# A change to a kernel

A Trainium2 kernel in raw Bass. Each change is traced through the code before it is run; then its result is given, and at the end why.

## The inputs

From the reference program:

~~~python
D_MODEL = 1024
BATCH = 1
SEQ = 256
DEPTH = 4
GRID_W = 64
CTX_LEN = 256
N_MIXERS = 3
Q_BLOCK = 128
ROPE_THETA = 10000.0
EPS = 1e-6
NEG_INF = -1e30
CONV_WIDTH = 3
N_MOD = 6
A_HEADS = 8
A_KV_HEADS = 2
A_HEAD_DIM = D_MODEL // A_HEADS
FILTER_BANDS = 16
FILTER_EMB_DIM = 1 + 2 * FILTER_BANDS
FILTER_WIDTH = 64
FILTER_SIN_FREQ = 1.0
DECAY_TARGET = 1e-2
DECAY_FAST_PCT = 0.3
DECAY_SLOW_PCT = 1.5
C_HEADS = 16
C_KV_HEADS = 2
C_HEAD_DIM = D_MODEL // C_HEADS
WINDOW = 128
D_FF = 2816
N_A = (DEPTH + 2) // 3
N_B = (DEPTH + 1) // 3
N_C = DEPTH // 3
kernel_name = "hybrid_interleaved_dit_ctx_prefix"
_drawn_inputs = setup_inputs
def setup_inputs(seed: int = 0) -> dict:
    key = jax.random.key(seed)
    ks = iter(jax.random.split(key, 40))
    def nrm(shape, scale=1.0):
        return jax.random.normal(next(ks), shape, jnp.float32) * scale
    d = D_MODEL
    a_cols = (A_HEADS + 2 * A_KV_HEADS) * A_HEAD_DIM
    c_cols = (C_HEADS + 2 * C_KV_HEADS) * C_HEAD_DIM
    return {
        'x': nrm((BATCH, SEQ, d)),
        'c': nrm((BATCH, d)),
        'ctx': nrm((BATCH, CTX_LEN, d)),
        'c_ctx': nrm((d,)),
        'mod_w': nrm((DEPTH, d, N_MOD * d), d ** -0.5),
        'mod_b': nrm((DEPTH, N_MOD * d), 0.02),
        'norm_g': 1.0 + nrm((DEPTH, 4, d), 0.05),
        'ffn_w_up': nrm((DEPTH, d, 2 * D_FF), d ** -0.5),
        'ffn_conv_w': nrm((DEPTH, CONV_WIDTH, D_FF), CONV_WIDTH ** -0.5),
        'ffn_conv_b': nrm((DEPTH, D_FF), 0.02),
        'ffn_w_down': nrm((DEPTH, D_FF, d), D_FF ** -0.5),
        'a_w_qkv': nrm((N_A, d, a_cols), d ** -0.5),
        'a_q_gain': 1.0 + nrm((N_A, A_HEAD_DIM), 0.05),
        'a_k_gain': 1.0 + nrm((N_A, A_HEAD_DIM), 0.05),
        'a_w_out': nrm((N_A, A_HEADS * A_HEAD_DIM, d), (A_HEADS * A_HEAD_DIM) ** -0.5),
        'b_w_in': nrm((N_B, d, 3 * d), d ** -0.5),
        'b_b_in': nrm((N_B, 3 * d), 0.02),
        'b_conv_w': nrm((N_B, CONV_WIDTH, 3 * d), CONV_WIDTH ** -0.5),
        'b_conv_b': nrm((N_B, 3 * d), 0.02),
        'b_f_w1': nrm((N_B, FILTER_EMB_DIM, FILTER_WIDTH), FILTER_EMB_DIM ** -0.5),
        'b_f_b1': nrm((N_B, FILTER_WIDTH), 0.1),
        'b_f_w2': nrm((N_B, FILTER_WIDTH, FILTER_WIDTH), FILTER_WIDTH ** -0.5),
        'b_f_b2': nrm((N_B, FILTER_WIDTH), 0.1),
        'b_f_w3': nrm((N_B, FILTER_WIDTH, FILTER_WIDTH), FILTER_WIDTH ** -0.5),
        'b_f_b3': nrm((N_B, FILTER_WIDTH), 0.1),
        'b_f_w4': nrm((N_B, FILTER_WIDTH, 2 * d), FILTER_WIDTH ** -0.5),
        'b_skip': nrm((N_B, d)),
        'b_w_out': nrm((N_B, d, d), d ** -0.5),
        'b_b_out': nrm((N_B, d), 0.02),
        'c_w_qkv': nrm((N_C, d, c_cols), d ** -0.5),
        'c_b_qkv': nrm((N_C, c_cols), 0.02),
        'c_sink': nrm((N_C, C_HEADS)),
        'c_w_out': nrm((N_C, C_HEADS * C_HEAD_DIM, d), (C_HEADS * C_HEAD_DIM) ** -0.5),
        'c_b_out': nrm((N_C, d), 0.02),
    }
def setup_inputs(seed=0):
    import zlib
    import numpy as np
    out = dict(_drawn_inputs(seed))
    spreads = {}
    factors = {'ffn_conv_b': 4.547,
     'a_q_gain': 4.871,
     'a_k_gain': 4.345,
     'b_b_in': 3.776,
     'b_conv_b': 4.085,
     'b_b_out': 23.629,
     'c_b_qkv': 4.864,
     'c_sink': 8.0,
     'c_b_out': 4.963}
    for name, (base, spread) in spreads.items():
        noise = np.random.default_rng([zlib.crc32(name.encode()), seed]).standard_normal(out[name].shape)
        drawn = base * np.exp(spread * noise) if base else spread * noise
        out[name] = jnp.asarray(drawn.astype(out[name].dtype))
    for name, factor in factors.items():
        out[name] = (out[name] * factor).astype(out[name].dtype)
    return out
~~~

## The kernel

This version passes the check below. Parts that the changes do not touch are left out, as marked.

~~~python
import math
from contextlib import ExitStack
import numpy as np
import concourse.bass as bass
from concourse import mybir
F32 = mybir.dt.float32
F32R = mybir.dt.float32r
ALU = mybir.AluOpType
ACT = mybir.ActivationFunctionType
AX = mybir.AxisListType
P = 128
D = 1024
KT = D // P
SEQ = 256
CTX = 256
TOK = SEQ + CTX
DEPTH = 4
# ... lines 18 to 29 left out
KIND = [i % 3 for i in range(DEPTH)]
# ... lines 31 to 42 left out
for _i in range(DEPTH):
    _k, _j = KIND[_i], _i // 3
# ... lines 45 to 138 left out
def build(nc, a, out):
    es = ExitStack()
    with es:
        def sem(name):
            return es.enter_context(nc.semaphore(name))
# ... lines 144 to 168 left out
        SQ_AT = cur[0]
        SQ = place("squares", [P, 2, TOK])
        RD = place("inv_sum", [P, 8, P], at=SQ_AT)
# ... lines 172 to 176 left out
        ident_t = place("ident", [P, P + 3])
# ... lines 178 to 189 left out
        small = place("small", [P, 6, 5, 2])
        q_scale = place("q_scale", [P, 2, 4 * A_HEADS])
        sinkb = place("sink", [P, C_HEADS])
        eps = place("eps", [P, 1])
        ident = ident_t[:, 0:P]
# ... lines 195 to 225 left out
                            ("x1v_tok", [P, 2, 2, 512], None), ("idft", [P, 4, SEQ], None))
        MG = [place(f"mod_unit{s}", [P, KT, TW], at=U_AT + 8 * D * s) for s in range(4)]
        MG += region(*((f"mod_unit{s}", [P, KT, TW], 8 * D * (s - 4)) for s in range(4, 8)))
        MG += region(*((f"mod_unit{s}", [P, KT, TW], 4 * (20 * TOK + ROPE_COLS) + 8 * D * (s - 8)) for s in range(8, 11)))
        FA = place("f_act", [P, 2, SEQ], at=SQ_AT)
        FT = place("f_arg", [P, 2, SEQ], at=SQ_AT + 8 * SEQ)
        VC = place("v_conv", [P, 2, TOK], at=MA_AT)
        cosT, sinT = RC[:, 0:SEQ], RC[:, SEQ:2 * SEQ]
        def rope_mat(m):
            return RC[:, 2 * SEQ + m * P:2 * SEQ + (m + 1) * P]
        maskT = RC[:, 2 * SEQ + 5 * P:ROPE_COLS].rearrange("p (b k) -> p b k", b=2)
        lo4 = es.enter_context(nc.psum_tensor("lo4", [P, 4, 512], F32))
        stat = es.enter_context(nc.psum_tensor("stat", [P, 512], F32))
        modp = es.enter_context(nc.psum_tensor("modp", [P, 512], F32))
        hi2 = es.enter_context(nc.psum_tensor("hi2", [P, 2, 512], F32))
        bank = [lo4[:, 0, :], lo4[:, 1, :], lo4[:, 2, :], lo4[:, 3, :], stat[:, :], modp[:, :], hi2[:, 0, :], hi2[:, 1, :]]
        raw_in = [sem("raw_in0"), sem("raw_in1"), sem("raw_in2")]
        hi_ready, lo_ready, tile_done = sem("hi_ready"), sem("lo_ready"), sem("tile_done")
        mod_in = [sem("mod_in0"), sem("mod_in1")]
        mod_step, mod_reduced, mod_final = sem("mod_step"), sem("mod_reduced"), sem("mod_final")
        mod_rows, mod_cols = sem("mod_rows"), sem("mod_cols")
        rows_in, rows_clear, const_in, x_in, tab_in = (sem("rows_in"), sem("rows_clear"), sem("const_in"),
                                                       sem("x_in"), sem("tab_in"))
        start_in = sem("start_in")
        consts_set, par_turned, par_ready, silu_ready = (sem("consts_set"), sem("par_turned"), sem("par_ready"),
                                                         sem("silu_ready"))
        x_done, x_biased, x_sq, x_base, x_root, x_t = (sem("x_done"), sem("x_biased"), sem("x_sq"), sem("x_base"),
                                                       sem("x_root"), sem("x_t"))
        h_added, h_sq, h_rooted, diag_ready = sem("h_added"), sem("h_sq"), sem("h_rooted"), sem("diag_ready")
        u_turned, u_diff = sem("u_turned"), sem("u_diff")
        gr_turned, gr_rows, gs_out, g_in, b_in = (sem("gr_turned"), sem("gr_rows"), sem("gs_out"), sem("g_in"),
                                                  sem("b_in"))
        c_in = sem("c_in")
        uh_ready, u_ready = sem("uh_ready"), sem("u_ready")
        group_in = [sem(f"group_in{g}") for g in range(len(MG))]
        group_done, group_rows, group_cols = sem("group_done"), sem("group_rows"), sem("group_cols")
        tap0, tap1, conv_done, silu_done = sem("tap0"), sem("tap1"), sem("conv_done"), sem("silu_done")
        mf_ready, mh_ready, ml_ready = sem("mf_ready"), sem("mh_ready"), sem("ml_ready")
        out_stored = sem("out_stored")
# ... lines 265 to 272 stand in the diff
        f_mm, f_arg, f_sin, f_h, f_spec, f_sev = (sem("f_mm"), sem("f_arg"), sem("f_sin"), sem("f_h"), sem("f_spec"),
                                                  sem("f_sev"))
        c_turned, c_vt_act, c_vt_dve, c_fwd, c_prod, c_y = (sem("c_turned"), sem("c_vt_act"), sem("c_vt_dve"),
                                                            sem("c_fwd"), sem("c_prod"), sem("c_y"))
        c_inv, c_skip, c_gated, c_hi, c_lo = sem("c_inv"), sem("c_skip"), sem("c_gated"), sem("c_hi"), sem("c_lo")
        dve_chain = sem("dve_chain")
        NL = [TOK if i < DEPTH - 1 else SEQ for i in range(DEPTH)]
        def col(name, r, n=1):
            return par[:, ROW0[name] + r:ROW0[name] + r + n]
        ATT = [i for i in range(DEPTH) if KIND[i] != 1]
        EV = {i: 12 if KIND[i] == 0 else 10 for i in ATT}
        HEADS = {i: A_HEADS if KIND[i] == 0 else C_HEADS for i in ATT}
        KINDS = {i: 3 if NL[i] == TOK else 2 for i in ATT}
        STEP = {i: 1 if KIND[i] == 0 else 2 for i in ATT}
        HALVES = {i: [(g * STEP[i] + e, t) for g in range(HEADS[i] // STEP[i]) for t in range(KINDS[i])
                      for e in range(STEP[i])] for i in ATT}
        NH = {i: len(HALVES[i]) for i in ATT}
        ND = {i: [sum(1 if t < 2 else 2 for h, t in HALVES[i][:x]) for x in range(NH[i] + 1)] for i in ATT}
        GROUPS = {i: HEADS[i] // STEP[i] for i in ATT}
        VCH = {i: 2 if KIND[i] == 0 else 1 for i in ATT}
        def ahead(per, i):
            return sum(per[j] for j in ATT if j < i)
        def turns_ahead(i):
            return 10 * len([j for j in ATT if j < i])
        def norms_ahead(i):
            return 3 * len([j for j in ATT if j < i and KIND[j] == 0])
        PAIRS = []
        for i in range(DEPTH):
            PAIRS += [("in", i, t) for t in range(12 if KIND[i] == 1 else 6)]
            PAIRS += [("up", i, t) for t in range(FM)]
        PAIR0 = {(ph, i): q for q, (ph, i, t) in enumerate(PAIRS) if t == 0}
        def released(q):
            ph, i, t = PAIRS[q]
            if ph == "in" and KIND[i] != 1:
                return q_evac, ahead(EV, i) + sum(len(cs) for cs in CH[i][:t + 1])
            if ph == "in":
                return z_evac, 2 * t + 2
            return (conv_done, i * FM + t + 2) if t % 2 == 0 else (mf_ready, i * FM + t + 1)
        def s_bank(x):
# ... lines 312 to 318 left out
        def evacuated(i, r):
            c = r if KIND[i] == 0 or r < 8 else 8
            order = [x for cs in CH[i] for x in cs]
            return ahead(EV, i) + order.index(c) + 1
        def roped(i, h):
            q, k = (h, 8 + 4 * h // A_HEADS // 2) if KIND[i] == 0 else (h // 2, 8 + 2 * h // C_HEADS)
            return turns_ahead(i) + max(TURNS[i].index(q), TURNS[i].index(k)) + 1
# ... lines 326 to 342 left out
        def has_bias(k):
            return k % 2 == 0 and KIND[k // 2] > 0
# ... lines 345 to 358 left out
        def gates(k, v):
            if k % 2 == 0:
                return (GH if KIND[k // 2] == 1 else GA)[:, v, :, :]
# ... lines 362 to 372 left out
        for i in range(DEPTH - 1):
            for ph, counts in (("out", [2]), ("up", [0] * 3 + [2 if t in range(5, FM, 2) else 1 for t in range(3, FM)]),
                               ("down", [2] * 9)):
                for t, m in enumerate(counts):
# ... lines 377 to 445 left out
        def _(pe):
            mm = nc.tensor.matmul
            def reduce_mod(k):
# ... lines 449 to 452 left out
                if u == 0:
                    pe.wait_ge(mod_final, layer + 1)
                    pe.wait_ge(gr_rows, layer)
# ... lines 456 to 462 left out
            def turn_mod(layer):
                pe.wait_ge(mod_rows, layer)
                nc.tensor.transpose(modp[:, P:2 * P], MT, ident).then_inc(mod_cols, 1)
            def turn_gates(i):
                pe.wait_ge(mod_final, i + 2)
                nc.tensor.transpose(modp[0:4 * KT, 2 * P:3 * P], gate[:, :, :, :].rearrange("p v j c -> p (v j c)"),
                                    ident).then_inc(gr_turned, 1)
# ... lines 470 to 490 left out
            def tile(n, q, N, hi, lo, first, last, kt0=0, arrive=None, s0=0, done=True, after=None, free=()):
# ... lines 492 to 495 left out
                for x in free:
# ... lines 497 to 500 left out
                for k in range(nr):
                    if arrive:
                        arrive(kt0 + k)
                    for m in range(w // P):
# ... lines 505 to 509 left out
                        ins = mm(o, l3[:, k, c], x, start=False, stop=(last and k == nr - 1))
# ... lines 511 to 518 left out
                if done:
                    ins.then_inc(tile_done, 1)
                    for x in END.get(n, []):
                        reduce_mod(x)
            def first_tiles(n, q, sub, widths):
# ... lines 524 to 530 left out
                for v in range(V):
                    ts = [t for t in range(2) if v * SEQ < widths[t]]
                    for t in ts:
                            late = v == 0 and V > 1 and t == 1
                            tile(n + t, q + t, (v + 1) * SEQ, UH, UL, True, True, s0=v * SEQ,
                                 free=evacuated_out(t) if v == 0 else (),
                                 arrive=(lambda k, v=v: pe.wait_ge(*u_part(sub, v, k))) if t == ts[0] else None,
# ... lines 538 to 559 left out
            def x_phase(k, X, Y, arrive, free):
# ... lines 561 to 568 left out
                def enter(h, b):
                    if h == 0:
                        for x in free(b):
# ... lines 572 to 575 left out
                def finished(h, b, ins):
                    if b < NB - 1:
                        ins.then_inc(x_done, 1)
                for t in range(2 * nt - 2):
# ... lines 580 to 582 left out
                    if k % 2 == 0 and tt == 1:
                        for j in range(nr):
                            arrive(kt + j)
                            for b in range(NB):
                                ins = step(n, h, b, j, kt, False, j == nr - 1)
                                if j == nr - 1:
                                    finished(h, b, ins)
# ... lines 590 to 592 left out
                    else:
                        for b in range(NB):
                            if tt == 0:
                                enter(h, b)
                            for j in range(nr):
                                if h == 0 and b == 0:
                                    arrive(kt + j)
                                ins = step(n, h, b, j, kt, tt == 0 and j == 0, tt == nt - 1 and j == nr - 1)
                            if tt == nt - 1:
                                finished(h, b, ins)
# ... lines 603 to 605 left out
                    ins.then_inc(tile_done, 1)
# ... lines 607 to 609 left out
                for b in range(NB):
                    if nt == 2:
                        enter(1, b)
                    for x in range(2):
# ... lines 614 to 616 left out
                        for j in range(nr):
                            ins = step(n + x, 1, b, j, kt, nt == 2 and x + j == 0, x == 1 and j == nr - 1)
                        if b == NB - 1:
                            ins.then_inc(tile_done, 1)
                    finished(1, b, ins)
# ... lines 622 to 632 left out
            for t in range(NPAR):
                last = nc.tensor.transpose(bank[6 + t // 4][:, (t % 4) * P:(t % 4 + 1) * P], PR[:, t, :], ident)
# ... lines 635 to 642 left out
            def turn_q(i, j):
                r = TURNS[i][j]
                g = turns_ahead(i) + j
                if j >= 2:
                    pe.wait_ge(q_roped, g - 1)
                if j == 0 and i > 0:
                    pe.wait_ge(gr_rows, i + 1)
# ... lines 650 to 652 left out
                if KIND[i] == 0:
# ... lines 654 to 669 left out
            def turn_v(i, j):
                pe.wait_ge(q_evac, ahead(EV, i) + EV[i])
                src = QK[:, EV[i] - VCH[i] + j, :]
                for t in range(4):
                    last = nc.tensor.transpose(o_bank(i, j)[:, t * P:(t + 1) * P], src[:, t * P:(t + 1) * P], ident)
                last.then_inc(v_turned, 1)
            def scores(i, xs):
                A, G, part = KIND[i] == 0, ahead(NH, i), HEADS[i] // 2
                subs = 1 if HALVES[i][xs[0]][1] < 2 else 2
                for x in xs:
                    h, t = HALVES[i][x]
                    pe.wait_ge(q_roped, roped(i, h))
                    if x >= 4:
                        pe.wait_ge(s_exp, G + x - 3)
                    elif x < 2:
                        pe.wait_ge(q_roped, turns_ahead(i) + 9 + x)
                    elif x == 2 and A:
                        pe.wait_ge(q_root, norms_ahead(i) + 3)
                    elif x == 3 and i == 0:
                        turn_gates(0)
                        pe.wait_ge(gr_rows, 1)
                for b in range(subs):
                    for x in xs:
                        h, t = HALVES[i][x]
# ... lines 694 to 698 left out
                        if t < 2:
                            ins = mm(s_bank(x), q[:, t * P:(t + 1) * P], k, start=True, stop=True)
                        else:
                            ins = mm(s_bank(x)[:, b * CTX:(b + 1) * CTX], q[:, SEQ + b * P:SEQ + (b + 1) * P],
                                     k[:, SEQ:TOK], start=True, stop=True)
                        if b == subs - 1:
                            ins.then_inc(s_ready, 1)
            def attention(i, issued):
                G, A = ahead(NH, i), KIND[i] == 0
                KN, W = KINDS[i], STEP[i]
                part = HEADS[i] // 2
                def turn(x):
                    h, t = HALVES[i][x]
                    pe.wait_ge(s_norm, G + x + 1)
                    if x >= 2:
                        pe.wait_ge(p_evac, G + x - 1)
# ... lines 715 to 717 left out
                    for kt in range(4 if t < 2 else 2):
                        for b in range(1 if t < 2 else 2):
                            at = kt * (1 if t < 2 else 2) + b
                            src = kt * P if t < 2 else (CTX if A else CTX + 4) * b + kt * P
                            last = mm(t_bank(i, x)[:, at * P:(at + 1) * P], p[:, src:src + P], RD[:, (ND[i][x] + b) % 8, :],
                                      start=True, stop=True)
                    last.then_inc(p_turned, 1)
                def pv(g, piece):
                    heads = range(W * g, W * g + W)
                    s = slice(SEQ, TOK) if piece == 2 else slice(0, SEQ)
                    if piece == 0:
                        if g == 0:
                            pe.wait_ge(v_ready, ahead(VCH, i) + VCH[i])
                            pe.wait_ge(*released(PAIR0["in", i] + 5))
                        if g >= 2:
                            pe.wait_ge(ao_lo, ahead(GROUPS, i) + g - 1)
                    pe.wait_ge(p_evac, G + W * (KN * g + max(2, piece + 1)))
# ... lines 735 to 750 left out
                for s in range(NH[i] // W):
                    for x in range(W * s, W * s + W):
                        turn(x)
                    while issued < min(NH[i], W * (s + 1) + 4):
# ... lines 755 to 760 left out
            def filter_stage(t):
                if t < 3:
                    if t == 0:
                        pe.wait_ge(tab_in, TAB_AT[1])
                        pe.wait_ge(gr_rows, 2)
# ... lines 766 to 793 left out
            def long_conv():
                def turn(w):
# ... lines 796 to 801 left out
                    for tt in range(2):
                        for c in range(4):
                            last = nc.tensor.transpose(bank[4 + tt][:, c * P:(c + 1) * P],
                                                       XV[:, 4 * hf + c, st * SEQ + tt * P:st * SEQ + (tt + 1) * P], ident)
# ... lines 806 to 839 left out
            for i in range(DEPTH):
                N = NL[i]
                n0, q0 = FIRST["in", i], PAIR0["in", i]
                if KIND[i] == 1:
# ... lines 844 to 851 left out
                    free = lambda b: ((c_prod, 32),)
                else:
                    first_tiles(n0, q0, 2 * i, (N, TOK))
                    issued = 0 if KIND[i] == 2 else 3 if i == 0 else 4
# ... lines 856 to 870 left out
                    attention(i, issued)
                    arrive = lambda k, G=ahead(GROUPS, i): pe.wait_ge(ao_lo, G + k + 1)
                    free = lambda b, i=i: ((p_evac, ahead(NH, i) + NH[i]),) if b < 2 else ((ao_lo, ahead(GROUPS, i) + GROUPS[i] - 3 + b),)
                x_phase(2 * i, UH, UL, arrive, free)
# ... lines 875 to 881 left out
        def _(act):
# ... lines 883 to 889 left out
            def o_square(k, h, b):
                i = k // 2
                if has_bias(k):
                    act.wait_ge(x_biased, x_count(k, h, b) - 2 * sum(XN[j] for j in range(k) if j % 2 or not KIND[j // 2]))
# ... lines 894 to 926 left out
            def gate_rows(i):
                act.wait_ge(gr_turned, i + 1)
                f(GR[0:4 * KT, :], modp[0:4 * KT, 2 * P:3 * P], ACT.Copy).then_inc(gr_rows, 1)
# ... lines 930 to 979 left out
            def exps(i, x):
                G, A = ahead(NH, i), KIND[i] == 0
                h, t = HALVES[i][x]
                sl = small[:, x % 6, :, :]
                p = PB[:, x % 6, :]
                act.wait_ge(s_max, G + x + 1)
                if not A:
                    act.wait_ge(sink_set, x + 1)
                if x >= 6:
                    act.wait_ge(p_turned, G + x - 5)
                if t < 2:
# ... lines 991 to 994 left out
                    last = f(dst, src, ACT.Exp, scale=sc, bias=sl[:, 1, 0:1], accum_out=sl[:, 2, 0:1])
                else:
                    for b in range(2):
# ... lines 998 to 1003 left out
                        last = f(dst, src, ACT.Exp, scale=sc, bias=sl[:, 1, b:b + 1], accum_out=sl[:, 2, b:b + 1])
                last.then_inc(s_exp, 1)
            def attention_in(i):
                n0, q0, A = FIRST["in", i], PAIR0["in", i], KIND[i] == 0
                def q_norm(r):
                    act.wait_ge(q_turned, turns_ahead(i) + TURNS[i].index(r) + 1)
                    if r == 7:
                        nb = NL[i] // P
                        f(q_scale[:, 0, :].rearrange("p (h b) -> p h b", b=4)[:, :, 0:nb],
                          bank[4][:, 0:4 * A_HEADS].rearrange("p (h b) -> p h b", b=4)[:, :, 0:nb], ACT.Sqrt,
# ... lines 1014 to 1017 left out
                def evac(t):
                    b0 = 2 * ((q0 + t) % 2)
                    for m, c in enumerate(CH[i][t]):
                        if A and c < 10:
# ... lines 1022 to 1024 left out
                            if j >= 4:
                                act.wait_ge(q_turned, turns_ahead(i) + j - 3)
# ... lines 1027 to 1047 left out
                for j in range(VCH[i]):
                    act.wait_ge(v_turned, ahead(VCH, i) + j + 1)
# ... lines 1050 to 1053 left out
            def attention(i):
                G, GG = ahead(NH, i), ahead(GROUPS, i)
                KN, W = KINDS[i], STEP[i]
                def evac(x):
                    h, t = HALVES[i][x]
                    act.wait_ge(p_turned, G + x + 1)
                    if h >= 4:
                        act.wait_ge(pv_done, GG + h // W - 4 // W + 1)
                    src = t_bank(i, x)
                    if t < 2:
                        dst = PT[:, h % 4, 0:2, :].rearrange("p a (c q) -> p (a c) q", c=2)[:, :, t * P:(t + 1) * P]
                        f(dst, src.rearrange("p (k q) -> p k q", k=4), ACT.Copy).then_inc(p_evac, 1)
                    else:
                        f(PT[:, h % 4, 2, :], src, ACT.Copy).then_inc(p_evac, 1)
                def o_hi(g):
                    N = NL[i]
                    act.wait_ge(pv_done, GG + g + 1)
                    f(UH[:, g, 0:N], o_bank(i, g)[:, 0:N], ACT.Copy).then_inc(ao_hi, 1)
                for s in range(NH[i] // W):
                    for x in range(W * s, W * s + W):
                        if x + 2 < NH[i]:
                            exps(i, x + 2)
                        if x == W * s and s >= KN + 2 and (s - KN - 2) % KN == 0:
                            o_hi((s - KN - 2) // KN)
                        evac(x)
                    if s == 2:
                        hi(FIRST["out", i] + 1)
                for g in range((NH[i] // W - 1 - KN - 2) // KN + 1, GROUPS[i]):
                    o_hi(g)
# ... lines 1083 to 1130 left out
            for i in range(DEPTH):
                N = NL[i]
                if KIND[i] == 1:
                    hyena_in()
                    long_conv()
                else:
                    attention_in(i)
                    attention(i)
# ... lines 1139 to 1162 left out
        def _(dve):
            tt, ts, stt = nc.vector.tensor_tensor, nc.vector.tensor_scalar, nc.vector.scalar_tensor_tensor
            chained = [0]
            def link(ins):
                chained[0] += 1
                ins.then_inc(dve_chain, 1)
                dve.wait_ge(dve_chain, chained[0])
# ... lines 1170 to 1176 left out
            def mod(k):
# ... lines 1178 to 1181 left out
                for j in range(2):
                    for v in range(2):
                        s = 2 * (2 * quarter + j) + v
                        acc = MA[u % 2][:, v, :]
                        if j + quarter == 0:
                            ts(acc, MR[:, k % 2, j, :], S2[:, s:s + 1], None, ALU.mult).then_inc(mod_step, 1)
# ... lines 1188 to 1190 left out
            def finish_mod(i, part):
                W = NMOD * KT
# ... lines 1193 to 1197 left out
                for v in range(2):
                    if i:
                        dst = modv[:, v, :].rearrange("p (u q) -> p q u", q=4)
                        src = modp[:, P:2 * P].rearrange("p (q u v) -> p v q u", q=4, v=2)[:, v, :, 0:MB // 2]
                        ins = tt(dst, src, col("mod_b", i * W, W).rearrange("p (u q) -> p q u", q=4), ALU.add)
                    else:
                        ins = tt(modv[:, v, c0:c1], modp[:, v * W + c0:v * W + c1], col("mod_b", c0, c1 - c0), ALU.add)
                link(ins)
                for v in range(2):
                    g = [col("norm_g", (4 * i + n) * KT, KT) for n in range(4)]
                    m = [modv[:, v, j * KT:(j + 1) * KT] for j in range(NMOD)]
                    if c0 == 0:
                        ins = stt(coef[:, v, 0, :], m[1], 1.0, g[0], ALU.add, ALU.mult)
                    if c1 == W:
                        tt(gate[:, v, 0, :], m[2], g[1], ALU.mult)
                        stt(coef[:, v, 1, :], m[4], 1.0, g[2], ALU.add, ALU.mult)
                        ins = tt(gate[:, v, 1, :], m[5], g[3], ALU.mult)
                ins.then_inc(mod_final, 1)
                dve.wait_ge(mod_final, i + 2 if i else part + 1)
            def o_bias(k, h, b):
                if not has_bias(k):
                    return
                bias = (BH if KIND[k // 2] == 1 else BA)[:, 2 * h:2 * h + 2, :]
                if h == 0 and b == 0:
                    dve.wait_ge(b_in, 16 * KIND[k // 2])
# ... lines 1223 to 1234 left out
            def o_base(k):
                NB = XN[k]
                dve.wait_ge(x_sq, x_count(k, 0, NB - 1))
                ts(SB[:, 0:NB], SS[:, 0, 0:NB], 1.0 / D, EPS, ALU.mult, ALU.add).then_inc(x_base, 1)
            def residual(k, b):
                dve.wait_ge(x_root, X0N[k] + b + 1)
                link(nc.vector.reciprocal(R1[:, 1, b:b + 1], R1[:, 0, b:b + 1]))
# ... lines 1242 to 1244 left out
            def diagonal(k, b):
                dve.wait_ge(h_rooted, B0[k] + b + 1)
                link(nc.vector.reciprocal(R2[:, 1, b:b + 1], R2[:, 0, b:b + 1]))
                ts(DIAG[:, b, :], ident, R2[:, 1, b:b + 1], None, ALU.mult).then_inc(diag_ready, 1)
            def u_los(k, v):
# ... lines 1250 to 1255 left out
                for c in range(KT):
# ... lines 1257 to 1259 left out
                    ts(UL[:, c, s], ULF[:, c, s], modv[:, v, shift + c:shift + c + 1], None, ALU.add).then_inc(u_ready, 1)
# ... lines 1261 to 1315 left out
            def rope(i, j):
                r = TURNS[i][j]
                g = turns_ahead(i) + j
                tmp, turned = RT[:, j % 2, 0:SEQ], bank[6 + j % 2]
                if KIND[i] == 0 and r >= 8:
                    dve.wait_ge(q_root, norms_ahead(i) + r - 7)
                    link(nc.vector.reciprocal(CV[:, r % 2, :], CV[:, r % 2, :]))
                    tt(QK[:, r, SEQ:TOK], QK[:, r, SEQ:TOK], CV[:, r % 2, SEQ:TOK], ALU.mult)
                dve.wait_ge(q_turned, g + 1)
                link(tt(tmp, turned[:, 0:SEQ], sinT, ALU.mult))
                if KIND[i] == 0 and r >= 8:
                    dve.wait_ge(q_cos, QCOS(i, j) + 1)
                    link(tt(tmp, tmp, QK[:, r, 0:SEQ], ALU.add))
                    tt(QK[:, r, 0:SEQ], tmp, CV[:, r % 2, 0:SEQ], ALU.mult).then_inc(q_roped, 1)
                elif r < 8:
                    dve.wait_ge(q_cos, QCOS(i, j) + 1)
                    tt(QK[:, r, 0:SEQ], tmp, QK[:, r, 0:SEQ], ALU.add).then_inc(q_roped, 1)
                else:
                    nc.vector.tensor_copy(KD[:, r - 8, SEQ:TOK], bank[4 + r % 2][:, SEQ:TOK])
                    link(tt(KD[:, r - 8, 0:SEQ], bank[4 + r % 2][:, 0:SEQ], cosT, ALU.mult))
                    tt(KD[:, r - 8, 0:SEQ], KD[:, r - 8, 0:SEQ], tmp, ALU.add).then_inc(q_roped, 1)
            def attention_in(i):
                n0 = FIRST["in", i]
                for t in range(5):
                    lo(n0 + t + 2)
                    if t == 0:
                        dve.wait_ge(*((tab_in, TAB_AT[i]) if i else (start_in, 32)))
                    for j in turned_in(i, t + 1):
                        rope(i, j)
            def attention(i):
                G, GG, A = ahead(NH, i), ahead(GROUPS, i), KIND[i] == 0
                KN, W = KINDS[i], STEP[i]
                scale = (A_DH if A else C_DH) ** -0.5
                def peak(x):
                    h, t = HALVES[i][x]
                    sl = small[:, x % 6, :, :]
                    dve.wait_ge(s_ready, G + x + 1)
                    nb = 1 if t < 2 else 2
                    if A:
                        return nc.vector.tensor_reduce(sl[:, 0, 0:nb], s_bank(x).rearrange("p (b k) -> p b k", b=nb), AX.X, ALU.max)
                    if x >= 6:
                        dve.wait_ge(p_turned, G + x - 5)
                    w = TOK // nb
                    for b in range(nb):
                        ins = nc.vector.tensor_tensor_reduce(PB[:, x % 6, b * (CTX + 4):b * (CTX + 4) + w],
                                                             s_bank(x)[:, b * CTX:b * CTX + w], maskT[:, t % 2, TOK - w:TOK], scale,
                                                             -3e38, ALU.add, ALU.max, sl[:, 0, b:b + 1])
                    return ins
                def negate(x):
                    h, t = HALVES[i][x]
                    sl = small[:, x % 6, :, :]
                    nb = 1 if t < 2 else 2
                    if A:
                        ins = tt(sl[:, 1, 0:nb], sl[:, 0, 0:nb], q_scale[:, 1, 4 * h + t:4 * h + t + nb], ALU.mult)
                    else:
                        ins = ts(sl[:, 1, 0:nb], sl[:, 0, 0:nb], sinkb[:, h:h + 1], -1.0, ALU.max, ALU.mult)
                    ins.then_inc(s_max, 1)
                def normalise(x):
                    h, t = HALVES[i][x]
# ... lines 1375 to 1387 stand in the diff
                    if x + 2 < NH[i]:
                        link(peak(x + 2))
                        negate(x + 2)
                def o_lo(g):
                    N = NL[i]
                    dve.wait_ge(ao_hi, GG + g + 1)
                    tt(UL[:, g, 0:N], o_bank(i, g)[:, 0:N], UH[:, g, 0:N].bitcast(F32), ALU.subtract).then_inc(ao_lo, 1)
                if A:
                    dve.wait_ge(q_root, norms_ahead(i) + 3)
                    nE = NL[i] // P
                    q3 = [q_scale[:, x, :].rearrange("p (h b) -> p h b", b=4)[:, :, 0:nE] for x in range(2)]
                    link(nc.vector.reciprocal(q3[0], q3[0]))
                    link(ts(q3[1], q3[0], -scale, None, ALU.mult))
                    link(ts(q3[0], q3[0], scale, None, ALU.mult))
                step(-2)
                step(-1)
                if i == 0:
                    finish_mod(0, 1)
                for s in range(NH[i] // W):
                    if s >= KN + 3 and (s - KN - 3) % KN == 0:
                        o_lo((s - KN - 3) // KN)
                    for x in range(W * s, W * s + W):
                        step(x)
                    if s == 3:
                        lo(FIRST["out", i] + 1)
                for g in range((NH[i] // W - 1 - KN - 3) // KN + 1, GROUPS[i]):
                    o_lo(g)
            def hyena_in():
                n0 = FIRST["in", 1]
                TWO_PI = 2.0 * math.pi
                C1 = 6.28125
                MAGIC = 1.5 * 2.0 ** 23
                for t in range(12):
                    lo(n0 + t + 2)
                    for m in range(2):
                        c = 2 * t + m
                        if t < 4:
                            cm, dst = c, X0[:, c, :]
                        else:
# ... lines 1427 to 1431 left out
                        link(stt(d3[:, :, 1:SEQ], z3[:, :, 0:SEQ - 1], col("b_conv_w", cm), d3[:, :, 1:SEQ], ALU.mult, ALU.add))
                        ins = stt(d3[:, :, 0:SEQ - 1], z3[:, :, 1:SEQ], col("b_conv_w", 6 * KT + cm), d3[:, :, 0:SEQ - 1],
                                  ALU.mult, ALU.add)
                        if t >= 4 and isv:
                            link(ins)
                            xv = XV[:, 2 * s + m, :]
                            tt(xv, xv, dst, ALU.mult).then_inc(z_conv, 1)
                        else:
                            ins.then_inc(z_conv, 1)
                    if t < 3:
# ... lines 1442 to 1446 left out
                        link(ts(x, bank[6][0:w, 0:SEQ], FBI[0:w, t:t + 1], None, ALU.add))
                        link(ts(n, x, 1.0 / TWO_PI, MAGIC, ALU.mult, ALU.add))
                        link(ts(n, n, -MAGIC, None, ALU.add))
                        link(stt(x, n, -C1, x, ALU.mult, ALU.add))
                        link(stt(x, n, -(TWO_PI - C1), x, ALU.mult, ALU.add))
                        ts(x, x, 3.1415925, -3.1415925, ALU.min, ALU.max).then_inc(f_arg, 1)
                    elif t < 7:
# ... lines 1454 to 1457 left out
                        if blk == 0:
                            link(stt(HD[:, blk, s], bank[7], not_first, DC[:, blk, s], ALU.mult, ALU.mult))
                        else:
                            link(tt(HD[:, blk, s], bank[7], DC[:, blk, s], ALU.mult))
                        link(tt(HS[:, blk, s], HS[:, blk, s], HD[:, blk, s], ALU.add))
# ... lines 1463 to 1505 left out
            for i in range(DEPTH):
                N = NL[i]
                if KIND[i] == 1:
                    hyena_in()
                    long_conv()
                else:
                    attention_in(i)
                    attention(i)
# ... lines 1514 to 1525 left out
                        stt(conv[m][:, :, 1:SEQ], gates_in[m][:, :, 0:SEQ - 1], col("ffn_conv_w", 3 * i * FM + c),
                            conv[m][:, :, 1:SEQ], ALU.mult, ALU.add).then_inc(tap1, 1)
                    for m in range(2):
                        c = 2 * s + m
                        dve.wait_ge(tap1, i * FM + c + 1)
                        stt(conv[m][:, :, 0:SEQ - 1], gates_in[m][:, :, 1:SEQ], col("ffn_conv_w", (3 * i + 2) * FM + c),
                            conv[m][:, :, 0:SEQ - 1], ALU.mult, ALU.add).then_inc(conv_done, 1)
                    for k in mods_at(n0 + 2 * s):
                        mod(k)
                    lo(n0 + 2 * s + 3)
                    for m in range(2):
                        c = 2 * s + m
                        dve.wait_ge(tile_done, n0 + 2 * s + 2)
                        dve.wait_ge(silu_done, i * FM + c + 1)
                        tt(CV[:, m, 0:N], CV[:, m, 0:N], bank[2 * ((q0 + 2 * s + 1) % 2) + m][:, 0:N],
                           ALU.mult).then_inc(mf_ready, 1)
                    for k in mods_at(n0 + 2 * s + 1):
                        mod(k)
                x_phase(2 * i + 1)
        @block.gpsimd
        def _(pool):
            tt = nc.gpsimd.tensor_tensor
            nc.gpsimd.memset(PR[:, :, :], 0.0).then_inc(rows_clear, 1)
            def load_gates(k):
                if k % 2 == 0:
                    pool.wait_ge(gr_rows, k // 2 + 1)
                    pool.dma_start(scratch[k // 2], GR[0:4 * KT, :]).then_inc(gs_out, 16)
                    pool.wait_ge(gs_out, 8 * k + 16)
                for v in range(OV[k]):
                    at = 16 * v + 8 * (k % 2)
                    src = scratch[k // 2:k // 2 + 1, at:at + KT, :].rearrange("o c t -> o (c t)").broadcast_to([P, D])
                    pool.dma_start(gates(k, v), src.rearrange("p (a t) -> p a t", a=4)).then_inc(g_in, 16)
            def load_bias(i):
                src = a["b_b_out" if KIND[i] == 1 else "c_b_out"]
                dst = BH if KIND[i] == 1 else BA
                pool.dma_start(dst[:, :, :].rearrange("p a c -> p (a c)"), src.broadcast_to([P, D])).then_inc(b_in, 16)
            def attention_in(i):
                pool.wait_ge(*((tab_in, TAB_AT[i]) if i else (start_in, 32)))
                for j, r in enumerate(TURNS[i]):
# ... lines 1565 to 1579 stand in the diff
                def y(w):
                    tmp = [SQ[:, 0, :], SQ[:, 1, :], CV[:, 0, :], CV[:, 1, :]]
                    for b in range(2):
                        pool.wait_ge(c_prod, 8 * w + 4 * b + 2)
                        y = YS[:, w % 2, b, :]
                        tt(y, y, tmp[2 * b], ALU.subtract).then_inc(c_y, 1)
                        pool.wait_ge(c_prod, 8 * w + 4 * b + 4)
                        y = YS[:, w % 2, 2 + b, :]
                        tt(y, y, tmp[2 * b + 1], ALU.add).then_inc(c_y, 1)
                def gate(w):
                    hf, st = divmod(w, 2)
                    s = slice(st * SEQ, (st + 1) * SEQ)
                    for c in range(4):
                        pool.wait_ge(c_skip, 4 * w + c + 1)
                        tt(XV[:, 4 * hf + c, s], XV[:, 4 * hf + c, s], X0[:, 4 * hf + c, s], ALU.mult).then_inc(c_gated, 1)
                    for c in range(4):
                        pool.wait_ge(c_hi, 4 * w + c + 1)
                        tt(UL[:, 4 * hf + c, s], XV[:, 4 * hf + c, s], UH[:, 4 * hf + c, s].bitcast(F32),
                           ALU.subtract).then_inc(c_lo, 1)
                y(0)
                for w in range(4):
                    if w < 3:
                        y(w + 1)
                    gate(w)
            def load_tables(i):
                pool.wait_ge(tile_done, FIRST["in", i])
                if KIND[i] == 0:
                    pool.dma_start(RC[:, 0:2 * SEQ + P], a["k_rope_a"]).then_inc(tab_in, 16)
                elif KIND[i] == 2:
                    pool.dma_start(RC[:, :], a["k_rope_c"]).then_inc(tab_in, 16)
            def load_filter():
                pool.wait_ge(tile_done, FIRST["in", 1])
                for dst, src in ((ZT[0:FEMB, :], a["k_zt"]), (FWT[0:FEMB, 0:FW], a["b_f_w1"][0]),
                                 (FWT[0:FW, FW:2 * FW], a["b_f_w2"][0]), (FWT[0:FW, 2 * FW:3 * FW], a["b_f_w3"][0]),
                                 (FWT[0:FW, 3 * FW:4 * FW], a["b_f_w3"][0]),
                                 (FBI[0:FW, 0:1], a["b_f_b1"].rearrange("o f -> f o")),
                                 (FBI[0:FW, 1:2], a["b_f_b2"].rearrange("o f -> f o")),
                                 (FBI[0:FW, 2:3], a["b_f_b3"].rearrange("o f -> f o")),
                                 (FBI[FW:2 * FW, 2:3], a["b_f_b3"].rearrange("o f -> f o")),
                                 (W4[0:FW, :], a["b_f_w4"][0, :, 0:D]), (W4[FW:2 * FW, :], a["b_f_w4"][0, :, D:2 * D]),
                                 (DC[:, :, :], a["k_decay"].rearrange("(b p) d -> p b d", p=P)),
                                 (DF[:, :, :], a["k_dft"].rearrange("(b p) d -> p b d", p=P))):
                    pool.dma_start(dst, src).then_inc(tab_in, 16)
            for i in range(DEPTH):
                N = NL[i]
                if i > 0:
                    load_tables(i)
                if KIND[i] == 1:
                    load_filter()
                    long_conv()
                    pool.wait_ge(c_prod, 32)
                    load_bias(i)
# ... lines 1632 to 1644 stand in the diff
                pool.wait_ge(tile_done, FIRST["down", i])
                load_gates(2 * i + 1)
def row_loads(a, rows):
    loads = []
    for name, k in ROWS:
        src = a[name]
        flat = src.rearrange({1: "(r q) -> r q", 2: "a (r q) -> (a r) q",
                              3: "a b (r q) -> (a b r) q"}[len(src.shape)], q=P)
        r = 0
        while r < k:
            g = ROW0[name] + r
            m = min(k - r, P - g % P)
            loads.append((rows[g % P:g % P + m, g // P, :], flat[r:r + m, :]))
            r += m
    return loads
SLAB_AT = 8320
MOD0 = 48
ROPE_COLS = 2 * SEQ + 5 * P + 2 * TOK
N_ROW_DMAS = sum((ROW0[name] + k - 1) // P - ROW0[name] // P + 1 for name, k in ROWS)
TAB_AT = {1: 16 * 13, 2: 16 * 15, 3: 16 * 16}
def QSUM(i):
    return 5 if i else 4
def QCOS(i, j):
    return (sum(10 if KIND[k] == 0 else 8 for k in range(i) if KIND[k] != 1)
            + sum(KIND[i] == 0 or r < 8 for r in TURNS[i][:j]))
_INS = ["x", "c", "ctx", "c_ctx", "mod_w", "mod_b", "norm_g", "ffn_w_up", "ffn_conv_w", "ffn_conv_b", "ffn_w_down",
        "a_w_qkv", "a_q_gain", "a_k_gain", "a_w_out", "b_w_in", "b_b_in", "b_conv_w", "b_conv_b", "b_f_w1", "b_f_b1",
        "b_f_w2", "b_f_b2", "b_f_w3", "b_f_b3", "b_f_w4", "b_skip", "b_w_out", "b_b_out", "c_w_qkv", "c_b_qkv",
        "c_sink", "c_w_out", "c_b_out"]
def kernel(**inputs):
    import concourse.bacc as bacc
    from concourse.bass_utils import run_bass_kernel_spmd
    nc = bacc.Bacc("TRN2", target_bir_lowering=False, num_devices=1,
                   dynamic_dma_scratch_size=8192)
    arrays = {name: np.ascontiguousarray(inputs[name]) for name in _INS}
    arrays.update(constants())
    aps = {name: nc.dram_tensor("in_" + name, v.shape, mybir.dt.from_np(v.dtype), kind="ExternalInput").ap()
           for name, v in arrays.items()}
    out = nc.dram_tensor("out_0", (1, SEQ, D), F32, kind="ExternalOutput").ap()
# ... lines 1684 to 1686 left out
~~~

## The check

Each version is built for the chip and then run in the instruction-level simulator with its race detector on. The run must end, and the outputs must be finite and agree with the reference within bounds. A version can fail by a data race, a semaphore race, a deadlock, NaN or inf, wrong values, a read of memory that it has not written, or a refusal by the build. The simulator fills memory that was never written with NaN and refuses most reads of bytes that still belong to an earlier tile. The race detector takes semaphore waits and drains, with what follows from them, as order. Queue order serves between TensorE's matmuls and transposes, except in the row-tile case below; on another engine it does not order a compute instruction's write after an earlier compute instruction's read, whatever the distance. It also counts as data races, when nothing orders them, two engines on one PSUM bank and 32-partition quadrant, reads included; two matmuls from different row tiles of one tiling mode into one bank and quadrant; and two Pool instructions in which different Q7 cores both read or both write the same 16 partitions, the cores being counted from each operand's start partition. A wait on an engine's compute instruction covers its earlier compute instructions. Most reads of SBUF or PSUM bytes last written under another tensor's name are refused, padding included.

## Change 1, to the kernel above

~~~diff
--- before.py
+++ after.py
@@ -265,8 +265,8 @@
         q_evac, q_sq, q_turned, q_root, q_cos, q_roped = (sem("q_evac"), sem("q_sq"), sem("q_turned"), sem("q_root"),
                                                           sem("q_cos"), sem("q_roped"))
         v_turned, v_ready = sem("v_turned"), sem("v_ready")
-        s_ready, s_max, s_exp, s_norm, sink_set = (sem("s_ready"), sem("s_max"), sem("s_exp"), sem("s_norm"),
-                                                   sem("sink_set"))
+        s_ready, s_max, s_exp, s_inv, s_norm, sink_set = (sem("s_ready"), sem("s_max"), sem("s_exp"), sem("s_inv"),
+                                                          sem("s_norm"), sem("sink_set"))
         p_turned, p_evac, pv_done, ao_hi, ao_lo = (sem("p_turned"), sem("p_evac"), sem("pv_done"), sem("ao_hi"),
                                                    sem("ao_lo"))
         z_evac, z_tap, z_conv = sem("z_evac"), sem("z_tap"), sem("z_conv")
@@ -1375,13 +1375,7 @@
                     nb = 1 if t < 2 else 2
                     sl = small[:, x % 6, :, :]
                     dve.wait_ge(s_exp, G + x + 1)
-                    free = [y for y in range(x) if ND[i][y] <= ND[i][x + 1] - 9]
-                    if free:
-                        dve.wait_ge(p_turned, G + free[-1] + 1)
-                    link(nc.vector.reciprocal(sl[:, 3, 0:nb], sl[:, 2, 0:nb]))
-                    for b in range(nb):
-                        ins = ts(RD[:, (ND[i][x] + b) % 8, :], ident, sl[:, 3, b:b + 1], None, ALU.mult)
-                    ins.then_inc(s_norm, 1)
+                    nc.vector.reciprocal(sl[:, 3, 0:nb], sl[:, 2, 0:nb]).then_inc(s_inv, 1)
                 def step(x):
                     if x >= 0:
                         normalise(x)
@@ -1565,15 +1559,31 @@
                     if KIND[i] == 0 or r < 8:
                         pool.wait_ge(q_turned, turns_ahead(i) + j + 1)
                         tt(QK[:, r, 0:SEQ], QK[:, r, 0:SEQ], cosT, ALU.mult).then_inc(q_cos, 1)
-            def sinks(i):
+            def attention(i):
                 G = ahead(NH, i)
-                for x, (h, t) in enumerate(HALVES[i]):
+                def sink(x):
+                    h, t = HALVES[i][x]
                     if x >= 6:
                         pool.wait_ge(p_turned, G + x - 5)
                     p = PB[:, x % 6, :]
                     dst = p[:, TOK:TOK + 1] if t < 2 else p[:, CTX:CTX + CTX + 5:CTX + 4]
                     src = sinkb[:, h:h + 1] if t < 2 else sinkb[:, h:h + 1].broadcast_to([P, 2])
                     nc.gpsimd.tensor_copy(dst, src).then_inc(sink_set, 1)
+                def diagonals(x):
+                    h, t = HALVES[i][x]
+                    sl = small[:, x % 6, :, :]
+                    pool.wait_ge(s_inv, G + x + 1)
+                    free = [y for y in range(x) if ND[i][y] <= ND[i][x + 1] - 9]
+                    if free:
+                        pool.wait_ge(p_turned, G + free[-1] + 1)
+                    for b in range(1 if t < 2 else 2):
+                        ins = nc.gpsimd.tensor_scalar(RD[:, (ND[i][x] + b) % 8, :], ident, sl[:, 3, b:b + 1], None, ALU.mult)
+                    ins.then_inc(s_norm, 1)
+                for x in range(-4, NH[i]):
+                    if KIND[i] == 2 and x + 4 < NH[i]:
+                        sink(x + 4)
+                    if x >= 0:
+                        diagonals(x)
             def long_conv():
                 pool.wait_ge(f_h, 4)
                 pool.dma_start(IF[:, :, :], a["k_idft"].rearrange("(j p) t -> p j t", p=P)).then_inc(tab_in, 16)
@@ -1632,13 +1642,16 @@
                     pool.wait_ge(c_fwd, 4)
                 else:
                     attention_in(i)
+                    if KIND[i] == 0:
+                        pool.wait_ge(gr_rows, i + 1)
+                        pool.wait_ge(q_roped, turns_ahead(i) + 10)
+                        load_gates(2 * i)
+                    attention(i)
                     if KIND[i] == 2:
-                        sinks(i)
-                        pool.wait_ge(s_ready, ahead(NH, i) + NH[i])
                         load_bias(i)
-                    pool.wait_ge(gr_rows, i + 1)
-                    pool.wait_ge(q_roped, turns_ahead(i) + 10)
-                load_gates(2 * i)
+                        pool.wait_ge(gr_rows, i + 1)
+                if KIND[i] > 0:
+                    load_gates(2 * i)
                 for c in range(FM):
                     pool.wait_ge(mh_ready, i * FM + c + 1)
                     tt(ML[:, c, 0:N], CV[:, c % 2, 0:N], MH[:, c, 0:N].bitcast(F32), ALU.subtract).then_inc(ml_ready, 1)
~~~

### Trace

1. Hunks in order.
 - Semaphores: `s_inv` is added, nothing else is renamed.
 - DVE `normalise`: only the reciprocal into `sl[:, 3, 0:nb]` stays, incrementing `s_inv`. The RD writes, a `link` and the `p_turned` wait leave.
 - Pool `sinks` becomes `attention`: `sink(x)` is unchanged, and `diagonals(x)` writes RD from `ident` and `sl[:, 3, b]` and increments `s_norm`. The loop runs x from -4.
 - Pool main loop: for KIND 0, the gate load, then `attention`. For KIND 2, `attention`, `load_bias`, `gr_rows`, gates. KIND 1 keeps `load_gates(2 * i)` after `c_fwd`.

2. Are the new Pool operands legal? RD, `ident` and `small` are SBUF, so the Trainium skill's rule that GpSimd cannot touch PSUM is respected. The scalar is a [P,1] slice on the same partitions. Every operand starts at partition 0, so core k keeps partitions 16k to 16k+15 in both input and output. The skill does not list `tensor_scalar` for Pool explicitly, and gives no rule against it. No shape or dtype differs from the DVE form.

3. Is the reciprocal's result visible to Pool? `.then_inc(s_inv, 1)` sits on the reciprocal, and Pool does `pool.wait_ge(s_inv, G + x + 1)`. Layer 0 starts at G=0, and x=0 waits for 1. `normalise` runs once for each x in 0..NH-1, so layer totals match `ahead(NH, i)`. Only DVE increments `s_inv` and only Pool increments `s_norm`, each in x order.

4. Slot reuse in `small`, six deep. Reciprocal(6) rewrites `sl[:, 3]` of slot 0, which diagonals(0) reads on Pool. DVE first waits for `s_exp` G+7. `exps(6)` waits for `p_turned` G+1, the end of turn(0), and turn(0) waited for `s_norm` G+1, from diagonals(0). So the read is finished. The accumulator `sl[:, 2]` that `exps(6)` writes was read by reciprocal(0); the same chain passes through `s_inv` and closes that too. For the last x the chain is identical with larger numbers.

5. The removed `link`: does DVE lose an order it used? After the reciprocal come `peak(x+2)`, which writes `sl[:, 0]` of slot (x+2)%6, and `negate(x+2)`, which writes `sl[:, 1]` there. Neither touches the reciprocal's bytes. The previous reader of that `sl[:, 0]` is negate(x-4); DVE has waited for `s_exp` G+x+1, which follows `s_max` G+x+1, so it is complete. The previous reader of `sl[:, 1]` is exps(x-4), covered by the same wait. `link(peak(x + 2))` still precedes `negate`.

6. The removed `p_turned` wait on DVE protected RD, and Pool now has it. A KIND 2 `peak` has its own `p_turned, G + x - 5` for PB. In KIND 0, ACT writes PB and has its own wait. `o_lo` waits for `ao_hi`.

7. RD slots, eight deep. In layer 2, t=0,1 use one block each and t=2 two. HALVES go t=0 for two heads, t=1 for two, t=2 for two, so ND = 0,1,2,3,4,6,8,9. For x=6, ND[7]-9 = 0 and the wait is for turn(0), the owner of block 0, which slot 0 replaces. For x=4 (blocks 4,5) ND[5]-9 is negative and there is no wait. For x=5, ND[6]-9 = -1, also none, as blocks 6,7 are fresh. The two-block increment is on the second Pool instruction, covering the first. PE waits for `s_norm` before reading.

8. RD lies over `squares`. Could Pool write there while older squares are in use? The wait for `s_inv` comes after everything DVE had waited for up to the reciprocal, the point from which DVE itself wrote RD before. At the end, later users of those bytes must follow the PE reads, and the PE reads follow `s_norm`; that carries Pool's writes along. Bytes read by PE are written under the RD name first. `ident` is ready by the same inheritance from DVE.

9. Pool order in layer 2. The loop issues sink(0..3), then sink(4), diagonals(0), sink(5), diagonals(1), sink(6), and so on. sink(6), at x=2, waits for `p_turned` G+1, needing diagonals(0): already issued. In general sink(x+4) needs turn(x-2), whose diagonals are earlier. diagonals(x) needs `s_exp` x+1, hence sink(x): earlier. At x=NH-1 no sink is left. No cycle here. Its wait on an old turn also meets no later Pool work.

10. `load_bias` in layer 2 lost `s_ready`. Pool has now waited for `s_inv` G+NH, which implies `s_exp`, `s_max` and `s_ready` G+NH; every `peak`, the mask's reader, precedes that reciprocal. The dropped `q_roped` follows from the last scores. Later loads keep their order in `g_in` and `b_in`, so counts stand.

11. KIND 0 needs attention: Pool waits for `gr_rows` i+1 before any diagonal. Can `gr_rows` depend on a diagonal? In layer 3, `turn_q` at j=0 waits for `gr_rows` 4 before attention, so no. In layer 0 the turn is inside `scores` at x==3, with `issued` starting at 3. If score 3 were first issued by the loop in PE `attention`, it would follow `turn(0)`, which waits for `s_norm` 1 from Pool, which would wait for `gr_rows` 1: a cycle.

12. Follow that. The lines from 856 to 870, between the assignment and `attention(i, issued)`, are left out. The printed value for KIND 2 is 0, yet `turn(0)` precedes the loop's issue of scores, so the passing kernel must issue KIND 2 scores in those lines and may top `issued` up to 4 for every kind. On DVE, `finish_mod(0, 1)` stands before `step(0)`, so `mod_final` 2 does not need `s_norm`, and `turn_gates(0)` can run before `turn(0)`. ACT's `attention` prints no `gate_rows`, so that call sits in unseen lines. The cycle is therefore possible but not shown; this point stays open.

13. The rest of the gate load: `gs_out` and `g_in` are DMA completions, and `q_roped` 10 comes from DVE `attention_in`. None needs a diagonal.

14. Weighing: buffers, counts and reuse all close. The riskiest new access is Pool's read of `sl[:, 3]`, and it closes through `act.wait_ge(p_turned, G + x - 5)` with `s_norm`. The one remaining threat is a layer 0 hang if score 3 is issued after `turn(0)`, which would be certain on every schedule. The KIND 2 value of 0 points to a top-up before `attention`, so the forecast leans to a pass, with deadlock as the alternative.

Verdict before the run: it passes the check (chance of passing: 64 in 100).

### Result

The version deadlocked.

~~~text
DeadlockException: Deadlock detected!
simulate(): machine quiescent with 29 timeline(s) still parked — deadlock:
  core 0 I-12831: parked on SemWait { wait: SyncWait { sync_type: semaphore, id: 135, ant_name: Some("gr_turned"), wait_mode: sem_ge_imm, wait_value: Some(1), wait_reg: None }, receive_overhead_ns: 8 }
  core 0 I-15421: parked on SemWait { wait: SyncWait { sync_type: semaphore, id: 173, ant_name: Some("s_ready"), wait_mode: sem_ge_imm, wait_value: Some(4), wait_reg: None }, receive_overhead_ns: 7 }
[cut]
~~~

## Trying a fix

Steps 11 and 12 name this cycle: one line waits for `gr_turned` 1, the other for `s_ready` 4, DVE's `peak(3)`; the rest is cut. The layer 0 gate load must follow the first diagonals; after `diagonals(1)` is the latest safe place, since `reciprocal(2)` follows `peak(3)`.

~~~diff
--- before.py
+++ after.py
@@ -1585,4 +1585,8 @@
                     if x >= 0:
                         diagonals(x)
+                    if KIND[i] == 0 and x == 1:
+                        pool.wait_ge(gr_rows, i + 1)
+                        pool.wait_ge(q_roped, turns_ahead(i) + 10)
+                        load_gates(2 * i)
             def long_conv():
                 pool.wait_ge(f_h, 4)
@@ -1643,8 +1647,4 @@
                 else:
                     attention_in(i)
-                    if KIND[i] == 0:
-                        pool.wait_ge(gr_rows, i + 1)
-                        pool.wait_ge(q_roped, turns_ahead(i) + 10)
-                        load_gates(2 * i)
                     attention(i)
                     if KIND[i] == 2:
~~~

`diagonals(0)` and `diagonals(1)` need only `s_inv` 1 and 2, which DVE raises before `peak(3)`. They release `turn(0)`, then score 3 with `turn_gates(0)` and `gr_rows` 1, so the load can proceed. Counts and DMA order stay. The remaining risks are a left-out PE line that puts score 3 later than `turn(1)`, or a race over RD or `small` that the deadlock hid; the trace closes the printed chains. Chance of passing: 80 in 100.

The patched version passed the check.

The run confirms that loading the gates after `diagonals(1)` ends the deadlock and leaves no fault that the check sees; the patched version was not run on a chip. It cures the fault. "the latest safe place" is false: once `diagonals(0)` frees `turn(0)`, a load later in the same Pool loop closes no ring. `diagonals(2)` now waits behind the load, in layer 3 too, where the early load closed no cycle.

## Why change 1 failed

The rule comes from the code: waits in a ring never end, whatever the timing. In the passing kernel DVE raised `s_norm`, so Pool's early wait for `gr_rows` held up nothing that `turn_gates(0)` needed. A chip would hang as well (not run); the Trainium skill's page on debugging hangs lists an unsatisfiable set of waits as a cause.

The trace in hindsight. Step 11 built the exact cycle: "it would follow `turn(0)`, which waits for `s_norm` 1 from Pool". Step 12 then let it go as "possible but not shown" and supposed that the left-out lines may top `issued` "up to 4 for every kind", which no printed line supports.

The printed code argued against that. `issued = 0 if KIND[i] == 2 else 3 if i == 0 else 4` gives layer 0 one score fewer than layer 3, and the score held back is the one at which `scores` calls `turn_gates(0)`. That leans against a top-up but does not exclude one, since lines 856 to 870 are left out. The run excludes it: DVE at `peak(3)` is past `finish_mod(0, 1)`, yet `gr_turned` 1 is still awaited, so PE had not reached `turn_gates(0)`. The loop in `attention` runs `turn(x)` before `while issued < min(NH[i], W * (s + 1) + 4)`, so score 3 falls after `turn(0)`.

The KIND 2 value of 0 suggests that layer 2 gets its first scores elsewhere; it says nothing of layer 0, so step 14 was wrong to rest its lean to a pass on that value.

Step 12 was right that `mod_final` 2 arrives before `step(0)`. The slot and ND counts in steps 4, 7 and 9 hold.

To carry over. When work that raises a semaphore moves to another engine, follow every wait already ahead of it on that engine's queue back to its source, and check that the source does not need the moved work; here one special starting value, 3, decided it.
